# A change to a kernel

A Trainium2 kernel in raw Bass. Each change is traced through the code before it is run; then its result is given, and at the end why.

## The inputs

From the reference program:

~~~python
D_MODEL = 1024
BATCH = 1
SEQ = 256
DEPTH = 2
N_HEADS = 8
HEAD_DIM = 64
ATTN_WIDTH = 512
ROPE_DIM = 16
ROPE_THETA = 500000.0
IDX_HEADS = 8
IDX_DIM = 32
IDX_ROPE_DIM = 8
TOPK_MAX = 256
Q_BLOCK = 128
POOL_GROUPS = 4
POOL_GROUP_DIM = 128
POOL_WIDTH = 512
POOL_WINDOWS = (2, 4, 8, 16)
D_FF = 2816
N_EXPERTS = 8
TOP_K_EXPERTS = 2
D_FF_EXPERT = 3584
N_DENSE = (DEPTH + 1) // 2
N_MOE = DEPTH // 2
EPS = 1e-6
IN_SPLIT_SIZES = (ATTN_WIDTH, ATTN_WIDTH, ATTN_WIDTH, IDX_HEADS * IDX_DIM, IDX_DIM, IDX_HEADS, POOL_WIDTH, D_MODEL, D_MODEL)
IN_WIDTH = 4392
kernel_name = 'hybrid_dsa_pool_moe_block'
_drawn_inputs = setup_inputs
def setup_inputs(seed: int = 0) -> dict:
    key = jax.random.key(seed)
    ks = jax.random.split(key, 20)
    def nrm(k, shape, scale):
        return jax.random.normal(k, shape, jnp.float32) * scale
    return {
        'x': nrm(ks[0], (BATCH, SEQ, D_MODEL), 1.0),
        'mix_norm': 1.0 + nrm(ks[1], (DEPTH, D_MODEL), 0.02),
        'w_in': nrm(ks[2], (DEPTH, D_MODEL, IN_WIDTH), D_MODEL ** -0.5),
        'q_norm': 1.0 + nrm(ks[3], (DEPTH, HEAD_DIM), 0.02),
        'k_norm': 1.0 + nrm(ks[4], (DEPTH, HEAD_DIM), 0.02),
        'w_pool': nrm(ks[5], (DEPTH, POOL_GROUPS, POOL_GROUP_DIM, POOL_GROUP_DIM), POOL_GROUP_DIM ** -0.5),
        'pool_scale': 1.0 + nrm(ks[6], (DEPTH, POOL_WIDTH), 0.1),
        'w_attn_proj': nrm(ks[7], (DEPTH, ATTN_WIDTH, D_MODEL), ATTN_WIDTH ** -0.5),
        'w_pool_proj': nrm(ks[8], (DEPTH, POOL_WIDTH, D_MODEL), POOL_WIDTH ** -0.5),
        'w_out': nrm(ks[9], (DEPTH, D_MODEL, D_MODEL), D_MODEL ** -0.5),
        'ffn_norm': 1.0 + nrm(ks[10], (DEPTH, D_MODEL), 0.02),
        'dense_w1': nrm(ks[11], (N_DENSE, D_MODEL, D_FF), D_MODEL ** -0.5),
        'dense_w3': nrm(ks[12], (N_DENSE, D_MODEL, D_FF), D_MODEL ** -0.5),
        'dense_w2': nrm(ks[13], (N_DENSE, D_FF, D_MODEL), D_FF ** -0.5),
        'moe_router': nrm(ks[14], (N_MOE, D_MODEL, N_EXPERTS), D_MODEL ** -0.5),
        'moe_w1': nrm(ks[15], (N_MOE, N_EXPERTS, D_MODEL, D_FF_EXPERT), D_MODEL ** -0.5),
        'moe_w3': nrm(ks[16], (N_MOE, N_EXPERTS, D_MODEL, D_FF_EXPERT), D_MODEL ** -0.5),
        'moe_w2': nrm(ks[17], (N_MOE, N_EXPERTS, D_FF_EXPERT, D_MODEL), D_FF_EXPERT ** -0.5),
    }
def setup_inputs(seed=0):
    import zlib
    import numpy as np
    out = dict(_drawn_inputs(seed))
    spreads = {}
    factors = {'q_norm': 4.132, 'k_norm': 2.883}
    for name, (base, spread) in spreads.items():
        noise = np.random.default_rng([zlib.crc32(name.encode()), seed]).standard_normal(out[name].shape)
        drawn = base * np.exp(spread * noise) if base else spread * noise
        out[name] = __import__('jax').numpy.asarray(drawn.astype(out[name].dtype))
    for name, factor in factors.items():
        out[name] = (out[name] * factor).astype(out[name].dtype)
    return out
~~~

## The kernel

This version passes the check below. Parts that the changes do not touch are left out, as marked.

~~~python
from contextlib import ExitStack
import numpy as np
import concourse.bass as bass
from concourse import mybir
F32 = mybir.dt.float32
FR = mybir.dt.float32r
I32 = mybir.dt.int32
U32 = mybir.dt.uint32
ALU = mybir.AluOpType
ACT = mybir.ActivationFunctionType
AX = mybir.AxisListType
P = 128
D = 1024
S = 256
TT = S // P
KC = D // P
HEADS, HD, ROT = 8, 64, 16
AW = HEADS * HD
IH, IDIM, IROT = 8, 32, 8
IDXW = IH * IDIM + IDIM + IH
TOPK = 64
GROUPS = 4
WINDOWS = (2, 4, 8, 16)
FF = 2816
E = 8
FFE = 3584
EPS = 1e-6
NEG = -1e38
MARK = -3e38
MASKED = -1e30
THETA = 500000.0
SLOTS = 4
LOOK = SLOTS
LEAD = 2
FULL = 2048
HALF = 1024
NB_D = FF // 256
NB_E = FFE // 512
KC_D = FF // P
KC_E = FFE // P
ZCOL = [0, 512, 1024, 1832, 3368, 3880, 2344, 2856]
ZQ, ZK, ZV, ZU, ZGP, ZGA = 0, 1, 2, 3, 4, 6
NZ = 1 + len(ZCOL)
MIX_CHUNKS = 2 + 2 * len(ZCOL) + 4 + 4
DENSE0 = MIX_CHUNKS
LAYER1 = DENSE0 + 2 * NB_D + KC_D
MOE0 = LAYER1 + MIX_CHUNKS
JOB_CHUNKS = 4 * NB_E + KC_E
NJ = 12
FILL0 = 7
C_ID, C_TRI, C_NEG, C_IOTA, C_ONE = 0, 128, 256, 384, 512
C_COS, C_SIN, C_COSI, C_SINI = 640, 656, 672, 680
C_END = 688
def chunk_words(c):
    m = c - (LAYER1 if c >= LAYER1 else 0)
    if m < 2:
        return (KC // 2) * IDXW
    if DENSE0 + 2 * NB_D <= c < LAYER1:
        return HALF
    return FULL
def build(nc, A, out):
    with ExitStack() as ctx:
        def sb(name, shape, dt=F32, where=ctx):
            return where.enter_context(nc.sbuf_tensor(name, shape, dt))
        def sem(name):
            return ctx.enter_context(nc.semaphore(name))
        cst = sb("shape_constants", [P, C_END])
        pcol = sb("param_columns", [P, 40])
        gain = sb("qk_gain", [P, 2, 2, HD])
        st = sb("norm_stats", [P, 4, TT])
# ... lines 71 to 78 left out
        X = sb("x_residual", [P, TT, D])
        hThi = sb("hT_hi", [P, KC, S], FR)
        hTlo = sb("hT_lo", [P, KC, S], FR)
        ident = cst[:, C_ID:C_ID + P]
# ... lines 83 to 96 left out
        PT = sb("probsT", [P, 2, HEADS, P], F32, mixer)
# ... lines 98 to 102 left out
        L = sb("logits", [P, HEADS, S], F32, att)
# ... lines 104 to 128 left out
        xrlo = sb("x_rows_lo", [P, TT, D], FR, moe)
        hehi, helo = hThi[:, :, 0:P], hTlo[:, :, 0:P]
        hidMhi = sb("hiddenM_hi", [P, KC_E, P], FR, moe)
        hidMlo = sb("hiddenM_lo", [P, KC_E, P], FR, moe)
# ... lines 133 to 147 left out
        pick = sb("overflow_pick", [P, NJ - E, E], F32, moe)
        past = sb("past_first_job", [P, TT, E], F32, moe)
        rowe = sb("row_by_expert", [P, TT, E], F32, moe)
        rowc = sb("row_picked", [P, 2, TT, E], F32, moe)
        rowf = sb("row_of_choice_f", [P, 2 * TT], F32, moe)
        rowu = sb("row_of_choice", [P, 2 * TT], U32, moe)
        picke = sb("overflow_experts", [P, NJ - E, E], F32, moe)
        ssq = sb("sumsq_second_half", [P, TT], F32, moe)
# ... lines 156 to 160 left out
        ixf = sb("router_index_f", [P, TT, 8], F32, moe)
        m0 = sb("mask_first", [P, TT, E], F32, moe)
        m1 = sb("mask_second", [P, TT, E], F32, moe)
        pr = sb("gate_probs", [P, 4, TT], F32, moe)
        pm = sb("slot_of_token", [P, TT, E], F32, moe)
# ... lines 166 to 179 left out
        xslot = nc.dram_tensor("x_by_slot", (NJ * P, D), F32).ap()
        yslot = nc.dram_tensor("y_by_slot", (NJ * P, D), F32).ap()
        bank = [ctx.enter_context(nc.psum_tensor(f"bank{i}", [P, 512], F32)) for i in range(8)]
        s_x = [sem(f"x_half_loaded{i}") for i in range(2)]
        s_cst = sem("identity_loaded")
        s_cst2 = sem("constants_loaded")
        s_par = sem("params_loaded")
        s_gn = sem("gains_loaded")
        s_wrl = sem("router_loaded")
        s_pool = [sem(f"pool_weights_loaded{i}") for i in range(2)]
        s_ld = [sem(f"chunk_loaded{i}") for i in range(2 * SLOTS)]
        s_hi = sem("chunk_hi")
        s_lo = sem("chunk_lo")
        s_use = sem("chunk_used")
        s_prt = sem("paramsT_done")
        s_pcol = sem("param_columns_ready")
        s_sq = sem("sumsq_done")
        s_ms = sem("meansq_done")
        s_rms = sem("rms_done")
        s_rs = sem("rstd_ready")
        s_lgs = sem("logits_in_sbuf")
        s_gp = sem("pool_branch_gated")
        s_tr = sem("transposed")
        s_thi = sem("hT_hi_done")
        s_tlo = sem("hT_lo_done")
        s_za = sem("z_evac_act")
        s_idx = sem("index_ready")
        s_idxT = sem("indexT_done")
        s_idxs = sem("indexT_in_sbuf")
        s_dot = sem("index_dots_done")
        s_rel = sem("relu_done")
        s_sc = sem("scores_done")
        s_qms = sem("qk_meansq")
        s_qrm = sem("qk_rms")
        s_qk = sem("qk_roped")
        s_qkT = sem("qkT_done")
        s_qks = sem("qkT_in_sbuf")
        s_lg = sem("qk_products")
        s_mx = sem("row_max_ready")
        s_ex = sem("exp_done")
        s_pt = sem("probsT_done")
        s_pta = sem("probsT_evac_act")
        s_ptd = sem("probsT_evac_dve")
        s_pv = sem("pv_done")
        s_ao = sem("attn_out_ready")
        s_aT = sem("aT_done")
# ... lines 226 to 258 left out
        s_xn = sem("x_scaled")
        s_row = sem("rows_ready")
        s_xsc = sem("x_rows_in_slots")
        s_xg = sem("x_slots_loaded")
# ... lines 263 to 284 left out
        def _(sp):
            def load(c, parts, dyn=0):
                if not (isinstance(dyn, int) and c < SLOTS):
                    sp.wait_ge(s_lo, dyn * SLOTS + (c - SLOTS + 1))
                for dst, src in parts:
                    sp.dma_start(dst, src).then_inc(s_ld[c % SLOTS], 16)
            def k_halves(c, w, rows, col, width):
                t = raw[:, c % SLOTS, 0:4 * width].rearrange("p (k n) -> p k n", n=width)
                v = w[rows:rows + 512, col:col + width].rearrange("(k p) n -> p k n", p=P)
                return [(t[:, 0:2], v[:, 0:2]), (t[:, 2:4], v[:, 2:4])]
            def up_pair(c, w1, w3, half, col):
                t = raw[:, c % SLOTS, :].rearrange("p (k n) -> p k n", n=512)
                rows = slice(half * 512, half * 512 + 512)
                return [(t[:, :, 256 * j:256 * j + 256],
                         w[rows, col].rearrange("(k p) n -> p k n", p=P)) for j, w in enumerate((w1, w3))]
            def down_row(c, w2, row):
                t = raw[:, c % SLOTS, 0:HALF]
                return [(t[:, 512 * j:512 * j + 512], w2[row, 512 * j:512 * j + 512]) for j in range(2)]
            def mixer_loads(l, c):
# ... lines 304 to 309 left out
                def fill_one(c):
                    if FILL0 <= c < FILL0 + len(fill):
                        if c == FILL0:
                            for s in s_x:
                                sp.wait_ge(s, 16)
                        sp.dma_start(fill[c - FILL0], X[:, c % 2, :]).then_inc(s_xz, 16)
                fill = [xslot[P * j:P * j + P, :] for j in range(NJ)] + [yslot[P * j:P * j + P, :] for j in range(E - 1, NJ)]
                for q, col in enumerate(ZCOL):
                    for h in range(2):
                        load(c, k_halves(c, w, 512 * h, col, 512))
# ... lines 320 to 338 left out
            for l in range(2):
                base = l * LAYER1
                mixer_loads(l, base)
                if l == 0:
# ... lines 343 to 350 left out
            def up_chunk(m, e, g):
                t = raw8[m % 8].rearrange("p (k n) -> p k n", n=512)
                v = (w1, w3)[m % 4 // 2][bass.ds(e * D + (m % 2) * 512, 512), bass.ds(g * 512, 512)
                                         ].rearrange("(k p) n -> p k n", p=P)
                for j in range(2):
                    sp.dma_start(t[:, 2 * j:2 * j + 2], v[:, 2 * j:2 * j + 2]).then_inc(s_ld[m % 8], 16)
            def down_chunk(m, e, g):
                sp.dma_start(raw8[m % 8][:, 0:HALF], w2[bass.ds(e * FFE + g * 512 + (m % 4) * P, P), :]
                             ).then_inc(s_ld[m % 8], 32)
            def group(load_chunk, i, e, first, g, more=0):
                for k in range(4):
                    sp.wait_ge(s_lo, i * JOB_CHUNKS + more + (MOE0 + first + k - 8 + 1))
                    load_chunk(first + k, e, g)
            def job_loads(i, e):
                with sp.Fori(0, 2) as it:
                    for u in range(2):
                        group(up_chunk, i, e, 8 + 4 * u, it * 2 + (2 + u), it * 8)
                group(up_chunk, i, e, 24, 6)
                sp.wait_ge(s_xsc, 2 * TT * 16)
                sp.wait_ge(s_g, i * 2 + 2)
                sp.dma_start(xg[:], xslot[bass.ds(i * P + P, P), :]).then_inc(s_xg, 16)
                group(down_chunk, i, e, 28, 0)
                with sp.Fori(0, 3) as it:
                    for u in range(2):
                        group(down_chunk, i, e, 32 + 4 * u, it * 2 + (1 + u), it * 8)
            def store_y(i):
                sp.wait_ge(m_y, i * 2 + (LEAD + 2))
                sp.dma_start(yslot[bass.ds(i * P, P), :], ysb[:]).then_inc(s_ys, 16)
            def next_job(i, e):
                for g in range(2):
                    group(up_chunk, i, e, JOB_CHUNKS + 4 * g, g)
                store_y(i)
# ... lines 383 to 401 left out
            sp.wait_ge(s_ys, njobs * 16)
            sp.nop().then_inc(s_go, 1)
            for nh in range(2):
                for t in range(TT):
# ... lines 406 to 410 left out
        def _(pool):
# ... lines 412 to 423 left out
            pool.wait_ge(s_xz, (2 * NJ - E + 1) * 16)
            pool.wait_ge(s_row, 1)
            for c in range(2):
                for t in range(TT):
                    if c == 0:
                        pool.wait_ge(s_xn, t + 1)
                    pool.indirect_dma_start(xslot, bass.IndirectOffsetOnAxis(rowu[:, c * TT + t:c * TT + t + 1], 0),
                                            xn[:, t, :], None).then_inc(s_xsc, 16)
            pool.wait_ge(s_rg, 1)
# ... lines 433 to 439 left out
        def _(act):
            steps = [0]
            def chain(ins):
                steps[0] += 1
                ins.then_inc(s_act, 1)
                act.wait_ge(s_act, steps[0])
            def split(c, n, dyn=0):
                act.wait_ge(s_ld[c % SLOTS], dyn * 32 + 32 * (c // SLOTS + 1))
                if not (isinstance(dyn, int) and c < SLOTS):
                    act.wait_ge(s_use, dyn * SLOTS + (c - SLOTS + 1))
                act.activation(whi[:, c % SLOTS, 0:n], raw[:, c % SLOTS, 0:n], ACT.Copy).then_inc(s_hi, 1)
            def split_m(m, n, dyn):
                act.wait_ge(s_ld[m % 8], dyn * 32 + 32 * (m // 8 + 1 + (MOE0 // SLOTS if m % 8 < 4 else 0)))
                act.wait_ge(s_use, dyn * 8 + (MOE0 + m - SLOTS + 1))
                act.activation(whi[:, m % SLOTS, 0:n], raw8[m % 8][:, 0:n], ACT.Copy).then_inc(s_hi, 1)
            def ahead(c):
                split(c + LOOK, chunk_words(c + LOOK) if c + LOOK < MOE0 else FULL)
            def hT_hi(te, scale0, js=range(4)):
                for j in js:
                    act.wait_ge(s_tr, 4 * te + j + 1)
                    if scale0 is None:
                        act.activation(hThi[:, 2 * j:2 * j + 2, :], bank[j][:].rearrange("p (k t) -> p k t", t=S),
                                       ACT.Copy).then_inc(s_thi, 1)
                        continue
                    for q in range(2):
                        k = 2 * j + q
                        ins = act.activation(hThi[:, k, :], bank[j][:, q * S:q * S + S], ACT.Copy,
                                             scale=pcol[:, scale0 + k:scale0 + k + 1])
                    ins.then_inc(s_thi, 1)
            def norm(k):
                if k:
                    act.wait_ge(s_xd, 2 * k)
                for t in range(TT):
                    act.activation(xs[:, t, :], X[:, t, :], ACT.Square, accum_out=st[:, 0, t:t + 1]).then_inc(s_sq, 1)
                act.wait_ge(s_ms, k + 1)
                act.activation(st[:, 2, :], st[:, 1, :], ACT.Sqrt).then_inc(s_rms, 1)
            def squares(nh, acc):
                for t in range(TT):
                    act.activation(xs[:, t, 512 * nh:512 * nh + 512], X[:, t, 512 * nh:512 * nh + 512], ACT.Square,
                                   accum_out=acc[:, t:t + 1]).then_inc(s_sq, 1)
            def layer(l, c0):
                def evac(n):
                    act.wait_ge(s_use, c0 + 2 * n + 2)
                    for t in range(TT):
                        src = bank[4 + 2 * (n % 2) + t]
                        dst, src = (zi[:, t, :], src[:, 0:IDXW]) if n == 0 else (zb[:, n - 1, t, :], src[:])
                        act.activation(dst, src, ACT.Sigmoid if n > ZGP else ACT.Copy,
                                       scale=st[:, 3, t:t + 1]).then_inc(s_za, 1)
                def relu(t):
                    nk = P * (t + 1)
                    act.wait_ge(s_dot, 2 * l + t + 1)
                    if t:
                        act.wait_ge(s_sc, 2 * l + 1)
                    for j in range(4):
                        ins = act.activation(L[:, 2 * j:2 * j + 2, 0:nk],
                                             bank[j][:].rearrange("p (c s) -> p c s", s=S)[:, :, 0:nk],
                                             ACT.Relu, scale=IDIM ** -0.5)
                    ins.then_inc(s_rel, 1)
                def exps(t):
                    nk = P * (t + 1)
                    src = L if t else L0
                    dst = Pr if t else L0
                    act.wait_ge(s_mx, 2 * l + t + 1)
                    for h in range(HEADS):
                        ins = act.activation(dst[:, h, 0:nk], src[:, h, 0:nk], ACT.Exp, bias=sx[:, t, 1, h:h + 1],
                                             accum_out=sx[:, t, 2, h:h + 1])
                    ins.then_inc(s_ex, 1)
# ... lines 507 to 556 left out
                for j in range(2):
                    act.wait_ge(s_pp, 2 * l + j + 1)
                    for q in range(2):
                        g = 2 * j + q
                        ins = act.activation(pThi[:, g, :], bank[2 + j][:, q * S:q * S + S], ACT.Copy,
                                             scale=pcol[:, 32 + 4 * l + g:33 + 4 * l + g])
                    ins.then_inc(s_phi, 1)
                ahead(c + 15)
# ... lines 565 to 581 left out
                ahead(c + 20)
                hT_hi(3 * l + 1, None, (0, 1))
                ahead(c + 21)
                hT_hi(3 * l + 1, None, (2, 3))
                ahead(c + 22)
                ahead(c + 23)
                ahead(c + 24)
                hT_hi(3 * l + 2, 16 + 8 * l, (0, 1))
                if l == 0:
                    ahead(c + 25)
                else:
                    act.activation(sq0[:, 0:1], cst[:, C_ONE:C_ONE + 1], ACT.Sqrt)
                    act.wait_ge(s_xd, 5)
                    squares(0, st[:, 0, :])
                hT_hi(3 * l + 2, 16 + 8 * l, (2, 3))
                if l == 0:
                    norm(1)
            for name, r, n in (("mix_norm", 0, 16), ("ffn_norm", 16, 16), ("pool_scale", 32, 8)):
                act.dma_start(prow[r:r + n, :], A[name].rearrange("l (k p) -> (l k) p", p=P)).then_inc(s_par, 16)
            for j, name in enumerate(("q_norm", "k_norm")):
                v = nrow[:].rearrange("o (l j d) -> o l j d", l=2, j=2)
                for l in range(2):
                    act.dma_start(v[:, l, j], A[name][l:l + 1, :]).then_inc(s_gn, 16)
            act.wait_ge(s_cst, 16)
            act.activation(sq0[:, 0:1], ident[:, 0:1], ACT.Copy)
            act.wait_ge(s_pcol, 1)
            hT_hi(0, 0, (0, 1))
            split(0, chunk_words(0))
            hT_hi(0, 0, (2, 3))
            for c in range(1, LOOK):
                split(c, chunk_words(c))
            norm(0)
            act.wait_ge(s_wrl, 16)
            act.activation(wrhi[:], wr[:], ACT.Copy).then_inc(s_wrh, 1)
            layer(0, 0)
            def silu_d(b, q):
                act.wait_ge(s_use, b * 2 + (DENSE0 + 2))
                for t in range(TT):
                    ins = act.activation(hsD[:, q, t, :], bank[4 + 2 * q + t][:, 0:256], ACT.Silu,
                                         scale=st[:, 3, t:t + 1])
                ins.then_inc(s_si, 1)
            def hid_hi_d(b, q):
                act.wait_ge(s_ft, b + 1)
                act.activation(hidDhi[:, bass.ds(b * 2, 2), :] if not isinstance(b, int) else hidDhi[:, 2 * b:2 * b + 2, :],
                               bank[q][:].rearrange("p (k t) -> p k t", t=S), ACT.Copy).then_inc(s_fhi, 1)
            ahead(DENSE0)
            act.wait_ge(s_rs, 2)
            silu_d(0, 0)
# ... lines 630 to 642 left out
            hid_hi_d(NB_D - 1, (NB_D - 1) % 2)
            c = DENSE0 + 2 * NB_D
            with act.Fori(0, 4) as it:
                for k in range(SLOTS):
                    split(c + k + LOOK, HALF, it)
            ahead(c + 16)
            ahead(c + 17)
            ahead(c + 18)
            hT_hi(3, 8, (0, 1))
            ahead(c + 19)
            hT_hi(3, 8, (2, 3))
            ahead(c + 20)
            norm(2)
            ahead(c + 21)
            layer(1, LAYER1)
            act.wait_ge(s_xd, 6)
            for t in range(TT):
                act.activation(xrhi[:, t, :], X[:, t, :], ACT.Copy).then_inc(s_xr, 1)
            squares(1, ssq)
            act.wait_ge(s_ms, 4)
            act.activation(st3[:, 2, 0:TT], st3[:, 1, 0:TT], ACT.Sqrt).then_inc(s_rms, 1)
            ahead(LAYER1 + MIX_CHUNKS - 1)
            def gathered_hi(i):
                for j in range(2):
                    act.wait_ge(s_g, i * 2 + (j + 1))
                    for q in range(4):
                        k = 4 * j + q
                        ins = act.activation(hehi[:, k, :], bank[2 + j][:, q * P:q * P + P], ACT.Copy,
                                             scale=pcol[:, 24 + k:25 + k])
                    ins.then_inc(s_ghi, 1)
            gathered_hi(0)
            act.nop().then_inc(m_y, LEAD)
            act.nop().then_inc(s_ys, 16)
            act.activation(silu0[:, 1:2], cst[:, C_ONE:C_ONE + 1], ACT.Exp)
            act.wait_ge(s_gd, 1)
            act.activation(pr[:, 1, :], pr[:, 0, :], ACT.Exp).then_inc(s_ge, 1)
            act.wait_ge(s_tab, 1)
            final = act.value_load(tabi[0:1, 14:15], min_val=E - 1, max_val=NJ - 2)
            act.activation(silu0[:, 0:1], cst[:, C_ONE:C_ONE + 1], ACT.Silu)
            act.activation(identR[:], ident, ACT.Copy).then_inc(s_idr, 1)
            act.wait_ge(s_rsj, 1)
            def job(i, last=False):
                j8 = i * (JOB_CHUNKS // 8)
                def silu_m(b, first):
                    act.wait_ge(s_use, i * JOB_CHUNKS + b * 4 + (MOE0 + 2))
                    if not first:
                        act.wait_ge(m_ft, i * NB_E + b)
                    act.activation(hsM[:], bank[4][:], ACT.Silu, scale=rs[:, 0:1]).then_inc(m_si, 1)
                def hid_hi_m(b, q):
                    act.wait_ge(m_ft, i * NB_E + b + 1)
                    dst = hidMhi[:, 4 * b:4 * b + 4, :] if isinstance(b, int) else hidMhi[:, bass.ds(b * 4, 4), :]
                    act.activation(dst, bank[q][:].rearrange("p (k t) -> p k t", t=P), ACT.Copy).then_inc(m_fhi, 1)
                def up_block(p, n, more=0, dyn=0, first=False):
# ... lines 696 to 744 left out
        def _(pe):
            def three(dst, ahi, alo, bhi, blo, start, stop):
                pe.matmul(dst, ahi, bhi, start=start, stop=False)
                pe.matmul(dst, ahi, blo, start=False, stop=False)
                return pe.matmul(dst, alo, bhi, start=False, stop=stop)
            def weights(c, n, width):
                s = c % SLOTS
                return [t[:, s, 0:n * width].rearrange("p (k n) -> p k n", n=width) for t in (whi, wlo)]
            def chunk(c, dst, ahi, alo, k0, width, start, stop, dyn=0, tiles=TT, n=4, between=None, rows=None):
                pe.wait_ge(s_hi, dyn * SLOTS + c + 1)
                bhi, blo = weights(c, n, width)
                for t in range(tiles):
                    if t == 1 and between is not None:
                        between()
                    for part, (a, b) in enumerate(((ahi, bhi), (alo, bhi), (ahi, blo))):
                        if t == 0 and part < 2 and rows is not None:
                            pe.wait_ge(rows[part], rows[2])
# ... lines 762 to 768 left out
            def transposes_hT(src, js=range(4)):
                for j in js:
                    for q in range(2):
                        for t in range(TT):
                            ins = pe.transpose(bank[j][:, q * S + t * P:q * S + t * P + P], src(2 * j + q, t), ident)
                    ins.then_inc(s_tr, 1)
            def x_T(k, n):
                if k:
                    pe.wait_ge(s_xd, 2 * k - 1 + n)
                transposes_hT(lambda kc, t: X[:, t, kc * P:kc * P + P], (2 * n, 2 * n + 1))
            def layer(l, c0, first=None):
                def z_block(n, half, between=None):
                    w = IDXW if n == 0 else 512
                    if half == 0 and n >= 2:
                        pe.wait_ge(s_za, 2 * NZ * l + 2 * (n - 1))
                    rows = (s_thi, s_tlo, 12 * l + 2 + 2 * half) if n == 0 else None
                    chunk(c0 + 2 * n + half, [bank[4 + 2 * (n % 2) + t][:, 0:w] for t in range(TT)], hThi, hTlo,
                          4 * half, w, half == 0, half == 1, between=between, rows=rows)
                def dots(t):
                    nk = P * (t + 1)
                    for hc in range(2):
                        for r in range(4):
                            rows = slice(32 * r, 32 * r + 32)
                            ins = pe.matmul(bank[r][:, hc * S:hc * S + nk], qiT[rows, hc, t * P:t * P + P],
                                            kiT[rows, 0:nk], start=True, stop=True)
                    ins.then_inc(s_dot, 1)
                def qk(t):
                    nk = P * (t + 1)
                    for hp in range(4):
                        for p in range(2):
                            rows = slice(64 * p, 64 * p + 64)
                            dst = bank[2 * p + hp // 2][:, (hp % 2) * S:(hp % 2) * S + S] if t else \
                                bank[p][:, hp * P:hp * P + P]
                            ins = pe.matmul(dst, qT[rows, hp, t * P:t * P + P], kT[rows, hp, 0:nk],
                                            start=True, stop=True)
                    ins.then_inc(s_lg, 1)
                def probs_T(t, j):
                    for q in range(2):
                        for h in range(4):
                            src = Pr[:, 4 * q + h, j * P:j * P + P] if t else L0[:, 4 * q + h, :]
                            ins = pe.transpose(bank[2 * ((t + j) % 2) + q][:, h * P:h * P + P], src, ident)
                        ins.then_inc(s_pt, 1)
                def pv(t):
                    for h in range(HEADS):
                        i = (h % 2) * 4 + h // 2
                        for j in range(t + 1):
                            ins = pe.matmul(bank[4 + t][:, h * HD:h * HD + HD], PT[:, j, i, :] if t else PT0[:, i, :],
                                            zb[:, ZV, j, h * HD:h * HD + HD], start=(j == 0), stop=(j == t))
                    ins.then_inc(s_pv, 1)
# ... lines 818 to 884 left out
                def attn_T():
                    pe.wait_ge(s_ao, 2 * (l + 1))
                    for j in range(2):
                        for q in range(2):
                            for t in range(TT):
                                k = 2 * j + q
                                ins = pe.transpose(bank[2 + j][:, q * S + t * P:q * S + t * P + P],
                                                   ao[:, t, k * P:k * P + P], ident)
                        ins.then_inc(s_aT, 1)
                def m_T(n):
                    pe.wait_ge(s_m, 2 * l + n + 1)
                    transposes_hT(lambda kc, t: zb[:, ZGA + kc // 4, t, (kc % 4) * P:(kc % 4) * P + P], (2 * n, 2 * n + 1))
# ... lines 897 to 915 left out
                chunk(c + 3, [bank[6 + t][:] for t in range(TT)], aThi, aTlo, 0, 512, True, True, between=lambda: m_T(0))
                chunk(c + 4, [bank[4 + t][:] for t in range(TT)], hThi, hTlo, 0, 512, True, False, between=lambda: m_T(1),
                      rows=(s_thi, s_tlo, 12 * l + 6))
                chunk(c + 5, [bank[6 + t][:] for t in range(TT)], hThi, hTlo, 0, 512, True, False)
# ... lines 920 to 935 left out
            def hiddenT_d(b, q):
                pe.wait_ge(s_hm, b + 1)
                for f in range(2):
                    for t in range(TT):
                        ins = pe.transpose(bank[q][:, f * S + t * P:f * S + t * P + P],
                                           hsD[:, q, t, f * P:f * P + P], ident)
                ins.then_inc(s_ft, 1)
            def block_d(b, q, c, dyn, prev=True, prev2=True, between=None):
                dst = [bank[4 + 2 * q + t][:] for t in range(TT)]
                chunk(c, dst, hThi, hTlo, 0, 512, True, False, dyn, between=between,
                      rows=None if prev else (s_thi, s_tlo, 10))
                if prev:
                    if prev2:
                        pe.wait_ge(s_flo, b - 2 + LEAD)
                    hiddenT_d(b - 1, 1 - q)
                chunk(c + 1, dst, hThi, hTlo, 4, 512, False, True, dyn, rows=None if prev else (s_thi, s_tlo, 12))
# ... lines 952 to 982 left out
            def keep_busy(n, b):
                for _ in range(n):
                    pe.matmul(bank[b][:], aThi[:, 0, 0:P], aThi[:, 0:2, :], start=True, stop=True)
# ... lines 986 to 1037 left out
            def job(i, last=False):
                jd = JOB_CHUNKS // SLOTS
                def hiddenT_m(b, q):
                    pe.wait_ge(m_hm, i * NB_E + b + 1)
                    for f in range(4):
                        ins = pe.transpose(bank[q][:, f * P:f * P + P], hsM[:, f * P:f * P + P], ident)
                    ins.then_inc(m_ft, 1)
                def up_block(b, dyn, q, first=False):
                    for j in range(2):
                        if not first:
                            pe.wait_ge((m_si, m_hm)[j], i * NB_E + b)
                        for h in range(2):
                            rows = (s_ghi, s_glo, i * 2 + (h + 1)) if first and j == 0 else None
                            chunk(MOE0 + 2 * j + h, [bank[4 + j][:]], hehi, helo, 4 * h, 512, h == 0, h == 1, dyn, tiles=1,
                                  rows=rows)
                        if j == 0 and not first:
                            pe.wait_ge(m_flo, i * NB_E + b - 2 + LEAD)
                            hiddenT_m(b - 1, 1 - q)
# ... lines 1056 to 1069 left out
                for k in range(KC_E):
# ... lines 1071 to 1078 left out
                    pe.wait_ge(s_hi, i * JOB_CHUNKS + c + 1)
                    for part, (h, w) in enumerate(((hidMhi, whi), (hidMlo, whi), (hidMhi, wlo))):
                        if part == 2:
                            pe.wait_ge(s_lo, i * JOB_CHUNKS + c + 1)
# ... lines 1083 to 1099 left out
        def _(dve):
            steps = [0]
            def chain(ins):
                steps[0] += 1
                ins.then_inc(s_dve, 1)
                dve.wait_ge(s_dve, steps[0])
            def split(c, n, dyn=0):
                dve.wait_ge(s_hi, dyn * SLOTS + c + 1)
                s = c % SLOTS
                dve.tensor_tensor(wlo[:, s, 0:n], raw[:, s, 0:n], whi[:, s, 0:n], ALU.subtract).then_inc(s_lo, 1)
            def split_m(m, n, dyn):
                dve.wait_ge(s_hi, dyn * 8 + (MOE0 + m + 1))
                dve.tensor_tensor(wlo[:, m % SLOTS, 0:n], raw8[m % 8][:, 0:n], whi[:, m % SLOTS, 0:n],
                                  ALU.subtract).then_inc(s_lo, 1)
            def ahead(c):
                split(c + LOOK, chunk_words(c + LOOK) if c + LOOK < MOE0 else FULL)
            def hT_lo(te, scale0, js=range(4)):
                for j in js:
                    dve.wait_ge(s_thi, 4 * te + j + 1)
                    if scale0 is None:
                        dve.tensor_tensor(hTlo[:, 2 * j:2 * j + 2, :], bank[j][:].rearrange("p (k t) -> p k t", t=S),
                                          hThi[:, 2 * j:2 * j + 2, :], ALU.subtract).then_inc(s_tlo, 1)
                        continue
                    for q in range(2):
                        k = 2 * j + q
                        ins = dve.scalar_tensor_tensor(hTlo[:, k, :], bank[j][:, q * S:q * S + S],
                                                       pcol[:, scale0 + k:scale0 + k + 1], hThi[:, k, :],
                                                       ALU.mult, ALU.subtract)
                    ins.then_inc(s_tlo, 1)
            def rsqrt(r, rms, ms, t):
                chain(dve.reciprocal(r, rms))
                chain(dve.tensor_tensor(t, r, r, ALU.mult))
                chain(dve.tensor_tensor(t, t, ms, ALU.mult))
                chain(dve.tensor_scalar(t, t, -0.5, 1.5, ALU.mult, ALU.add))
                chain(dve.tensor_tensor(r, r, t, ALU.mult))
            def norm(k):
                dve.wait_ge(s_sq, TT * (k + 1))
                chain(dve.tensor_scalar(st[:, 1, :], st[:, 0, :], 1.0 / D, EPS, ALU.mult, ALU.add))
                dve.nop().then_inc(s_ms, 1)
                dve.wait_ge(s_rms, k + 1)
                rsqrt(st[:, 3, :], st[:, 2, :], st[:, 1, :], st[:, 0, :])
                dve.nop().then_inc(s_rs, 1)
            def rope(v, half, cos, sin, tmp):
                x1, x2 = v[:, :, :, 0:half], v[:, :, :, half:2 * half]
                dve.tensor_tensor(tmp[0], x1, cos, ALU.mult)
                dve.tensor_tensor(tmp[1], x2, sin, ALU.mult)
                dve.tensor_tensor(tmp[2], x2, cos, ALU.mult)
                chain(dve.tensor_tensor(tmp[3], x1, sin, ALU.mult))
                dve.tensor_tensor(x1, tmp[0], tmp[1], ALU.subtract)
                return dve.tensor_tensor(x2, tmp[2], tmp[3], ALU.add)
            def table(off, half, heads):
                v = cst[:, off:off + TT * half].rearrange("p (t o d) -> p t o d", t=TT, o=1)
                return v.broadcast_to([P, TT, heads, half])
            def layer(l, c0):
# ... lines 1154 to 1156 left out
                def tmps(heads, half):
                    n = TT * heads * half
                    return [flat[:, i * n:i * n + n].rearrange("p (t h d) -> p t h d", t=TT, h=heads) for i in range(4)]
                def scores(t):
# ... lines 1161 to 1170 left out
                    chain(dve.tensor_tensor(d, d, cst[:, C_NEG:C_NEG + P], ALU.add))
                    dve.nop().then_inc(s_sc, 1)
                def top8():
                    for t in range(TT):
                        ins = dve.max(m8[:, t, :], work_t[t])
                    chain(ins)
                    for t in range(TT):
                        ins = dve.match_replace(work_t[t], m8[:, t, :], work_t[t], MARK)
                    chain(ins)
                def gain_of(b):
                    g = gain[:, l, b:b + 1, :].broadcast_to([P, TT * HEADS, HD])
                    v = zb[:, b].rearrange("p t (h d) -> p (t h) d", d=HD)
                    chain(dve.tensor_tensor(v, v, g, ALU.mult))
                def rope_of(b):
                    v = zb[:, b].rearrange("p t (h d) -> p t h d", d=HD)
                    return rope(v, ROT // 2, table(C_COS, ROT // 2, HEADS), table(C_SIN, ROT // 2, HEADS),
                                tmps(HEADS, ROT // 2))
                def mask_logits(t):
                    nk = P * (t + 1)
                    src = L[:] if t else L0
                    dve.wait_ge(s_lgs, 6 * l + 2 + 4 * t)
                    ma = madd[:, t * P:t * P + nk].rearrange("p (o s) -> p o s", o=1).broadcast_to([P, HEADS, nk])
                    chain(dve.tensor_tensor(src, src, ma, ALU.add))
                def row_max(t):
                    chain(dve.tensor_reduce(sx[:, t, 0, :], L[:] if t else L0, AX.X, ALU.max))
                    dve.tensor_scalar(sx[:, t, 1, :], sx[:, t, 0, :], -1.0, None, ALU.mult).then_inc(s_mx, 1)
                def gate_pool(nh):
                    dve.wait_ge(s_use, c0 + 2 * NZ + nh + 1)
                    for t in range(TT):
                        v = zb[:, ZGP + nh, t]
                        ins = dve.tensor_tensor(v, v, bank[6 + t][:], ALU.mult)
                    ins.then_inc(s_gp, 1)
                def merge(nh):
                    dve.wait_ge(s_use, c0 + 2 * NZ + 3 + nh)
                    ga, gp = zb[:, ZGA + nh], zb[:, ZGP + nh]
                    for t in range(TT):
                        ins = dve.tensor_tensor(ga[:, t], ga[:, t], bank[4 + 2 * nh + t][:], ALU.mult)
                    chain(ins)
                    dve.tensor_tensor(ga, ga, gp, ALU.add).then_inc(s_m, 1)
                def add_out(nh):
                    dve.wait_ge(s_use, c0 + MIX_CHUNKS - 1 + nh)
                    if l == 0 and nh == 0:
                        dve.wait_ge(s_xz, (2 * NJ - E + 1) * 16)
                    for t in range(TT):
                        v = X[:, t, 512 * nh:512 * nh + 512]
                        ins = dve.tensor_tensor(v, v, bank[4 + 2 * nh + t][:], ALU.add)
                    ins.then_inc(s_xd, 1)
# ... lines 1218 to 1234 left out
                chain(dve.tensor_tensor(flat, zq, zq, ALU.mult))
                chain(dve.tensor_reduce(hs32[:, 2, :], flat.rearrange("p (g d) -> p g d", d=HD), AX.X, ALU.add))
                chain(dve.tensor_scalar(hs32[:, 0, :], hs32[:, 2, :], 1.0 / HD, EPS, ALU.mult, ALU.add))
                dve.nop().then_inc(s_qms, 1)
                ahead(c + 6)
                dve.wait_ge(s_qrm, l + 1)
# ... lines 1241 to 1265 left out
                for j in range(2):
                    dve.wait_ge(s_phi, 2 * l + j + 1)
                    for q in range(2):
                        g = 2 * j + q
                        ins = dve.scalar_tensor_tensor(pTlo[:, g, :], bank[2 + j][:, q * S:q * S + S],
                                                       pcol[:, 32 + 4 * l + g:33 + 4 * l + g], pThi[:, g, :],
                                                       ALU.mult, ALU.subtract)
                    ins.then_inc(s_plo, 1)
# ... lines 1274 to 1299 left out
                hT_lo(3 * l + 1, None, (0, 1))
                merge(1)
                ahead(c + 20)
                hT_lo(3 * l + 1, None, (2, 3))
                ahead(c + 21)
                ahead(c + 22)
                ahead(c + 23)
                add_out(0)
                ahead(c + 24)
                hT_lo(3 * l + 2, 16 + 8 * l, (0, 1))
                add_out(1)
                if l == 0:
                    ahead(c + 25)
                hT_lo(3 * l + 2, 16 + 8 * l, (2, 3))
                if l == 0:
                    norm(1)
            for s in (s_flo, m_flo):
                dve.nop().then_inc(s, LEAD)
            dve.wait_ge(s_prt, 1)
            dve.tensor_copy(pcol[:], bank[6][:, 0:40]).then_inc(s_pcol, 1)
            dve.wait_ge(s_pcol, 1)
            hT_lo(0, 0, (0, 1))
            split(0, chunk_words(0))
            hT_lo(0, 0, (2, 3))
            split(1, chunk_words(1))
            for c in range(2, LOOK):
                split(c, chunk_words(c))
            norm(0)
            dve.wait_ge(s_wrh, 1)
            dve.tensor_tensor(wrlo[:], wr[:], wrhi[:], ALU.subtract).then_inc(s_wrh, 1)
            layer(0, 0)
            def mul_d(b, q):
                dve.wait_ge(s_si, b + 1)
                for t in range(TT):
                    ins = dve.scalar_tensor_tensor(hsD[:, q, t, :], bank[4 + 2 * q + t][:, 256:512],
                                                   st[:, 3, t:t + 1], hsD[:, q, t, :], ALU.mult, ALU.mult)
                ins.then_inc(s_hm, 1)
            def hid_lo_d(b, q):
                dve.wait_ge(s_fhi, b + 1)
                hi, lo = (x[:, 2 * b:2 * b + 2, :] if isinstance(b, int) else x[:, bass.ds(b * 2, 2), :]
                          for x in (hidDhi, hidDlo))
                dve.tensor_tensor(lo, bank[q][:].rearrange("p (k t) -> p k t", t=S), hi, ALU.subtract).then_inc(s_flo, 1)
            ahead(DENSE0)
# ... lines 1343 to 1361 left out
            def add_down(nh):
                for t in range(TT):
                    v = X[:, t, 512 * nh:512 * nh + 512]
                    ins = dve.tensor_tensor(v, v, bank[4 + 2 * t + nh][:], ALU.add)
                ins.then_inc(s_xd, 1)
# ... lines 1367 to 1371 left out
            hT_lo(3, 8, (0, 1))
            dve.wait_ge(s_use, LAYER1)
            add_down(1)
            ahead(c + 19)
# ... lines 1376 to 1378 left out
            ahead(c + 21)
            layer(1, LAYER1)
            dve.wait_ge(s_rt, 1)
            dve.tensor_copy(lgT, bank[4][0:E, 0:S]).then_inc(s_lt, 1)
# ... lines 1383 to 1392 left out
            for t in range(TT):
                dve.tensor_scalar(m0[:, t, :], iota8, ixf[:, t, 0:1], None, ALU.is_equal)
                ins = dve.tensor_scalar(m1[:, t, :], iota8, ixf[:, t, 1:2], None, ALU.is_equal)
            chain(ins)
            chain(dve.tensor_tensor(tmp8[:], m0[:], m1[:], ALU.add))
            dve.nop().then_inc(s_mk, 1)
            def rows_lo(t):
                dve.wait_ge(s_xr, t + 1)
                dve.tensor_tensor(xrlo[:, t, :], X[:, t, :], xrhi[:, t, :], ALU.subtract).then_inc(s_xrl, 1)
# ... lines 1402 to 1414 left out
            chain(dve.scalar_tensor_tensor(ms2, st[:, 0, :], 1.0 / D, ms2, ALU.mult, ALU.add))
            dve.nop().then_inc(s_ms, 1)
            over, cum, rank, one8 = (ov[:, i, :] for i in range(4))
            nq = NJ - E
            dve.wait_ge(s_pos, 2)
            dve.tensor_scalar(over, bank[7][:, 0:E], float(P), None, ALU.is_gt)
            chain(dve.memset(one8, 1.0))
            chain(dve.tensor_tensor_scan(cum, one8, over, 0.0, ALU.mult, ALU.add))
            chain(dve.tensor_tensor(rank, cum, over, ALU.mult))
            dve.tensor_copy(tabf[:, 0:E], iota8)
            dve.memset(tabf[:, NJ:14], 0.0)
            dve.tensor_scalar(tabf[:, 14:15], cum[:, E - 1:E], float(E - 1), None, ALU.add)
            dve.tensor_scalar(tabf[:, 15:16], cum[:, E - 1:E], float(E), None, ALU.add)
            number = cst[:, C_IOTA + 1:C_IOTA + 1 + nq].rearrange("p (q o) -> p q o", o=1).broadcast_to([P, nq, E])
            chain(dve.tensor_tensor(pick[:], ov[:, 2:3, :].broadcast_to([P, nq, E]), number, ALU.is_equal))
            iotas = cst[:, C_IOTA:C_IOTA + E].rearrange("p (o e) -> p o e", o=1)
            dve.tensor_tensor(picke[:], pick[:], iotas.broadcast_to([P, nq, E]), ALU.mult)
            dve.tensor_scalar(past[:], pm[:], float(P), None, ALU.is_ge)
            dve.scalar_tensor_tensor(rowe[:], iotas.broadcast_to([P, TT, E]), float(P), pm[:], ALU.mult, ALU.add)
            chain(dve.scalar_tensor_tensor(one8, iota8, -1.0, rank, ALU.mult, ALU.add))
            dve.tensor_reduce(tabf[:, E:NJ], picke[:], AX.X, ALU.add)
            chain(dve.tensor_scalar(one8, one8, float(E - 2), float(P), ALU.add, ALU.mult))
            chain(dve.tensor_tensor(past[:], past[:], ov[:, 3:4, :].broadcast_to([P, TT, E]), ALU.mult))
            dve.tensor_copy(tabi[:], tabf[:]).then_inc(s_tab, 1)
            chain(dve.tensor_tensor(rowe[:], rowe[:], past[:], ALU.add))
            for c, m in enumerate((m0, m1)):
                ins = dve.tensor_tensor(rowc[:, c], m[:], rowe[:], ALU.mult)
            chain(ins)
            chain(dve.tensor_reduce(rowf[:], rowc[:].rearrange("p c t e -> p (c t) e"), AX.X, ALU.add))
            dve.tensor_copy(rowu[:], rowf[:]).then_inc(s_row, 1)
            def gates():
                dve.wait_ge(s_ge, 1)
                chain(dve.tensor_scalar(pr[:, 2, :], pr[:, 1, :], 1.0, None, ALU.add))
                chain(dve.reciprocal(pr[:, 2, :], pr[:, 2, :]))
                chain(dve.tensor_tensor(pr[:, 3, :], pr[:, 1, :], pr[:, 2, :], ALU.mult))
            def gathered_lo(i):
                for j in range(2):
                    dve.wait_ge(s_ghi, i * 2 + (j + 1))
                    for q in range(4):
                        k = 4 * j + q
                        ins = dve.scalar_tensor_tensor(helo[:, k, :], bank[2 + j][:, q * P:q * P + P],
                                                       pcol[:, 24 + k:25 + k], hehi[:, k, :], ALU.mult, ALU.subtract)
                    ins.then_inc(s_glo, 1)
            gathered_lo(0)
            dve.wait_ge(s_r0, 1)
            chain(dve.tensor_scalar(st3[:, 1:3, TT:TT + 1], bank[6][:, 16:18].rearrange("p (a o) -> p a o", o=1), EPS, None, ALU.max))
            rsqrt(st3[:, 3, :], st3[:, 2, :], st3[:, 1, :], st3[:, 0, :])
            dve.nop().then_inc(s_rs, 1)
            dve.tensor_copy(rs[:], st3[:, 3, TT:TT + 1]).then_inc(s_rsj, 1)
            dve.tensor_tensor(pr[:, 0, :], pr[:, 0, :], st3[:, 3, 0:TT], ALU.mult).then_inc(s_gd, 1)
            split(LAYER1 + MIX_CHUNKS - 1 + LOOK, FULL)
            gates()
            dve.wait_ge(s_tab, 1)
            final = dve.value_load(tabi[0:1, 14:15], min_val=E - 1, max_val=NJ - 2)
            def last_rows():
                row = rowf[:].rearrange("p (c t) -> p c t", t=TT)
                chain(dve.tensor_scalar(lbase[:], tabf[:, 14:15], float(P), None, ALU.mult))
                chain(dve.tensor_scalar(lrel[:], row, lbase[:], None, ALU.subtract))
                dve.tensor_tensor(lpos[:], lrel[:, 0, :], lrel[:, 1, :], ALU.max)
                chain(dve.tensor_scalar(lin[:], lrel[:], 0.0, None, ALU.is_ge))
                for t in range(TT):
                    ins = dve.tensor_scalar(selR[:, t, :], cst[:, C_IOTA:C_IOTA + P], lpos[:, t:t + 1], None, ALU.is_equal)
                ins.then_inc(s_sel, 1)
            def last_gates():
                row = rowf[:].rearrange("p (c t) -> p c t", t=TT)
                for c in range(2):
                    ins = dve.tensor_tensor(lrow[:, c, :], row[:, 1 - c, :], row[:, c, :], ALU.subtract)
                dve.tensor_tensor(egate[:], pr[:, 2:4, :], lin[:], ALU.mult)
                chain(ins)
                chain(dve.tensor_tensor(lrow[:], lrow[:], lin[:], ALU.mult))
                chain(dve.tensor_tensor(lrow[:], lrow[:], row, ALU.add))
                dve.tensor_copy(rowg[:], lrow[:].rearrange("p c t -> p (c t)")).then_inc(s_rg, 1)
                chain(dve.tensor_tensor(lgate[:], egate[:, 0, :], egate[:, 1, :], ALU.add))
                chain(dve.tensor_tensor(egate[:], pr[:, 2:4, :], egate[:], ALU.subtract))
            def job(i, last=False):
                j8 = i * (JOB_CHUNKS // 8)
                def mul_m(b):
                    dve.wait_ge(m_si, i * NB_E + b + 1)
                    dve.wait_ge(s_use, i * JOB_CHUNKS + b * 4 + (MOE0 + 4))
                    dve.scalar_tensor_tensor(hsM[:], bank[5][:], rs[:, 0:1], hsM[:], ALU.mult, ALU.mult).then_inc(m_hm, 1)
                def hid_lo_m(b, q):
                    dve.wait_ge(m_fhi, i * NB_E + b + 1)
                    dve.tensor_tensor(hidMlo[:, 4 * b:4 * b + 4, :], bank[q][:].rearrange("p (k t) -> p k t", t=P),
                                      hidMhi[:, 4 * b:4 * b + 4, :], ALU.subtract).then_inc(m_flo, 1)
                def up_block(b, n):
                    m = 4 * b + LOOK
                    split_m(m, n, j8)
                    split_m(m + 1, n, j8)
                    if b:
                        hid_lo_m(b - 1, (b - 1) % 2)
                    split_m(m + 2, n, j8)
                    mul_m(b)
                    split_m(m + 3, n, j8)
# ... lines 1508 to 1546 left out
def shape_constants():
# ... lines 1548 to 1561 left out
    band = np.zeros((GROUPS, S, S))
    for g, w in enumerate(WINDOWS):
        for t in range(S):
            band[g, max(0, t - w + 1):t + 1, t] = 1.0 / min(t + 1, w)
# ... lines 1566 to 1568 left out
_INS = ["x", "mix_norm", "w_in", "q_norm", "k_norm", "w_pool", "pool_scale", "w_attn_proj", "w_pool_proj", "w_out",
        "ffn_norm", "dense_w1", "dense_w3", "dense_w2", "moe_router", "moe_w1", "moe_w3", "moe_w2"]
def kernel(**inputs):
    import concourse.bacc as _bacc
    from concourse.bass_utils import run_bass_kernel_spmd as _run
    nc = _bacc.Bacc("TRN2", target_bir_lowering=False, num_devices=1)
    arrays = {f"in_{n}": np.ascontiguousarray(inputs[n]) for n in _INS}
    arrays["in_consts"], arrays["in_pool_band"] = shape_constants()
    A = {n[3:]: nc.dram_tensor(n, a.shape, mybir.dt.from_np(a.dtype), kind="ExternalInput").ap()
         for n, a in arrays.items()}
    o = nc.dram_tensor("out_0", (1, S, D), F32, kind="ExternalOutput").ap()
    build(nc, A, o)
    r = _run(nc, [arrays], core_ids=[0])
    return r.results[0]["out_0"]
~~~

## The check

Each version is built for the chip and then run in the instruction-level simulator with its race detector on. The run must end, and the outputs must be finite and agree with the reference within bounds. A version can fail by a data race, a semaphore race, a deadlock, NaN or inf, wrong values, a read of memory that it has not written, or a refusal by the build. The simulator fills memory that was never written with NaN and refuses most reads of bytes that still belong to an earlier tile.

## Change 1, to the kernel above

~~~diff
--- before.py
+++ after.py
@@ -605,7 +605,7 @@
             act.wait_ge(s_cst, 16)
             act.activation(sq0[:, 0:1], ident[:, 0:1], ACT.Copy)
             act.wait_ge(s_pcol, 1)
-            hT_hi(0, 0, (0, 1))
+            hT_hi(0, 0, (0,))
             split(0, chunk_words(0))
             hT_hi(0, 0, (2, 3))
             for c in range(1, LOOK):
@@ -661,7 +661,6 @@
             squares(1, ssq)
             act.wait_ge(s_ms, 4)
             act.activation(st3[:, 2, 0:TT], st3[:, 1, 0:TT], ACT.Sqrt).then_inc(s_rms, 1)
-            ahead(LAYER1 + MIX_CHUNKS - 1)
             def gathered_hi(i):
                 for j in range(2):
                     act.wait_ge(s_g, i * 2 + (j + 1))
@@ -671,6 +670,7 @@
                                              scale=pcol[:, 24 + k:25 + k])
                     ins.then_inc(s_ghi, 1)
             gathered_hi(0)
+            ahead(LAYER1 + MIX_CHUNKS - 1)
             act.nop().then_inc(m_y, LEAD)
             act.nop().then_inc(s_ys, 16)
             act.activation(silu0[:, 1:2], cst[:, C_ONE:C_ONE + 1], ACT.Exp)
@@ -1318,6 +1318,11 @@
             dve.wait_ge(s_prt, 1)
             dve.tensor_copy(pcol[:], bank[6][:, 0:40]).then_inc(s_pcol, 1)
             dve.wait_ge(s_pcol, 1)
+            dve.wait_ge(s_tr, 2)
+            for q in range(2):
+                ins = dve.tensor_scalar(hThi[:, 2 + q, :], bank[1][:, q * S:q * S + S], pcol[:, 2 + q:3 + q], None, ALU.mult)
+            ins.then_inc(s_thi, 1)
+            dve.wait_ge(s_thi, 2)
             hT_lo(0, 0, (0, 1))
             split(0, chunk_words(0))
             hT_lo(0, 0, (2, 3))
@@ -1436,12 +1441,6 @@
             chain(dve.tensor_scalar(one8, one8, float(E - 2), float(P), ALU.add, ALU.mult))
             chain(dve.tensor_tensor(past[:], past[:], ov[:, 3:4, :].broadcast_to([P, TT, E]), ALU.mult))
             dve.tensor_copy(tabi[:], tabf[:]).then_inc(s_tab, 1)
-            chain(dve.tensor_tensor(rowe[:], rowe[:], past[:], ALU.add))
-            for c, m in enumerate((m0, m1)):
-                ins = dve.tensor_tensor(rowc[:, c], m[:], rowe[:], ALU.mult)
-            chain(ins)
-            chain(dve.tensor_reduce(rowf[:], rowc[:].rearrange("p c t e -> p (c t) e"), AX.X, ALU.add))
-            dve.tensor_copy(rowu[:], rowf[:]).then_inc(s_row, 1)
             def gates():
                 dve.wait_ge(s_ge, 1)
                 chain(dve.tensor_scalar(pr[:, 2, :], pr[:, 1, :], 1.0, None, ALU.add))
@@ -1456,6 +1455,12 @@
                                                        pcol[:, 24 + k:25 + k], hehi[:, k, :], ALU.mult, ALU.subtract)
                     ins.then_inc(s_glo, 1)
             gathered_lo(0)
+            chain(dve.tensor_tensor(rowe[:], rowe[:], past[:], ALU.add))
+            for c, m in enumerate((m0, m1)):
+                ins = dve.tensor_tensor(rowc[:, c], m[:], rowe[:], ALU.mult)
+            chain(ins)
+            chain(dve.tensor_reduce(rowf[:], rowc[:].rearrange("p c t e -> p (c t) e"), AX.X, ALU.add))
+            dve.tensor_copy(rowu[:], rowf[:]).then_inc(s_row, 1)
             dve.wait_ge(s_r0, 1)
             chain(dve.tensor_scalar(st3[:, 1:3, TT:TT + 1], bank[6][:, 16:18].rearrange("p (a o) -> p a o", o=1), EPS, None, ALU.max))
             rsqrt(st3[:, 3, :], st3[:, 2, :], st3[:, 1, :], st3[:, 0, :])
~~~

### Trace

1. The hunks in order.
- ACT prologue: `hT_hi(0, 0, (0, 1))` becomes `(0,)`, so ACT drops its j=1 write of `hThi[:, 2:4]` from bank 1 and one `s_thi` increment.
- ACT, MoE entry: `ahead(LAYER1 + MIX_CHUNKS - 1)` moves behind `gathered_hi(0)`; it touches `s_ld`, `s_use`, `whi`, `s_hi`.
- DVE prologue: a new `s_tr` wait of 2, two `tensor_scalar` writes of `hThi[:, 2]` and `hThi[:, 3]` from bank 1, one `s_thi` increment, and a `s_thi` wait of 2.
- DVE, MoE entry: the block from `rowe` to `rowu` with `s_row` moves behind `gathered_lo(0)`.

2. Values and legality of the new DVE pair. For q=0 and q=1 it reads bank 1 columns 0:256 and 256:512 with `pcol[:, 2:3]` and `pcol[:, 3:4]`, as the ACT loop did for k=2 and k=3. VectorE may read PSUM, and the output is SBUF. DVE already writes `hTlo`, also FR. `pcol` is complete through `dve.wait_ge(s_pcol, 1)`. Bank 1 is complete at `s_tr` 2, since PE increments it once per j in order. ACT reads bank 0 meanwhile, a different bank.

3. Total of `s_thi`: formerly ACT gave 4 in this prologue. Now ACT gives 3 (j=0,2,3) and DVE 1, so the total stays 4 and later thresholds such as `12 * l + 6` keep their values. No wait is starved: DVE needs `s_tr` 2 and then ACT's j=0.

4. What does a value of 2 mean now? Formerly one FIFO engine made all the increments, so 2 meant j=0 and j=1. Now ACT runs j=0, `split(0)`, j=2, j=3, while DVE runs j=1. `split(0)` waits for `s_ld[0]` at 32 only; c=0 is below SLOTS, so it has no `s_use` wait. Then `act.wait_ge(s_tr, 3)` asks for PE's third transpose group. No printed ACT line waits for DVE's j=1 write. With the third transpose available, ACT j=0 plus ACT j=2 makes `s_thi` 2 with DVE's increment outstanding.

5. Who relies on that 2? PE's first z block has `rows = (s_thi, s_tlo, 12 * l + 2 + 2 * half)`, giving 2 at l=0, half=0. In `chunk`, part 0 at t=0 waits on `rows[0]` alone, and that product takes k0 = 0 with n=4, so it covers `hThi[:, 2:4]`. The `s_tlo` wait comes only at part 1. `s_hi` 1 comes from ACT. On the schedule of step 4, PE could read k=2 and 3 before DVE wrote them.

6. Does DVE's own wait close this? `dve.wait_ge(s_thi, 2)` is meant to cover both ACT j=0 and its own pair before `hT_lo(0, 0, (0, 1))`. Any two increments include ACT j=0, because ACT is FIFO, so `hT_lo` j=0 is sound. For j=1 the count can again be ACT j=0 plus ACT j=2, and the Trainium skill says that consecutive DVE instructions without a semaphore can read stale tails. This wait does not name its producer either.

7. Could PE hold its third transpose behind the first wait? `x_T(0, 1)` has no `s_xd` wait for k=0. Its call is in left-out lines, as is the use of `first` in `layer`. If it were passed as `between` of chunk 0, the PE wait of 2 would precede `s_tr` 3 and only ACT j=0 and DVE j=1 could meet it. No printed line shows this for layer 0, so this closing stays unproved. The `s_thi` 4 wait at half 1 needs all four increments and is sound.

8. The moved ACT split is for chunk MOE0+3: it waits for `s_use` at MOE0. `gathered_hi(0)` waits for `s_g` 1 and 2. DVE consumes this split's `s_hi` only after `gathered_lo(0)`, which needs `s_ghi`, now issued earlier. PE's expert chunks come behind `s_ghi`. No printed cycle arises; `gather` is left out.

9. The moved row block reads `rowe`, `past`, `m0`, `m1`, and no line of `gathered_lo` writes them. `past` is completed by its `chain`. `rowu` feeds Pool after `s_row`; `rowf` is read later in `last_rows`. SP's `s_xsc` wait stands behind job 0's up groups. `chain` counts in issue order, so its thresholds agree. Only a dependence of left-out `gather` on `s_row` would hang, and nothing printed suggests one.

10. Weighing: the two MoE moves close on printed lines apart from `gather`. The prologue split gives `s_thi` two unordered producers while thresholds of 2 on PE and DVE still intend particular increments. That fault is possible on a schedule rather than certain in timing, yet a detector that follows order would meet it at the first block. The forecast is a semaphore race, with the resulting early read of `hThi[:, 2:4]` behind it; the unseen placement of `x_T(0, 1)` is the main doubt.

Verdict before the run: it fails with a semaphore race (chance of passing: 20 in 100).

### Result

The version failed with a semaphore race.

~~~text
SemaphoreRace: DVE (I-6485) waits for semaphore $129 hT_hi_done >= 2, which can be met by Activation (I-1289) (incremented it to 1), DVE (I-6483) (incremented it to 2) and also by Activation (I-1289) (incremented it to 1), Activation (I-1294) (incremented it to 3), Activation (I-1297) (incremented it to 4): on hardware the wait may pass after either.
~~~

## Trying a fix

Steps 4 and 6 found this: the DVE wait on `s_thi` for 2 can count DVE I-6483, or ACT I-1294 or I-1297 in its place, after ACT I-1289. The repair must order ACT j=0, DVE j=1, ACT j=2, which also covers PE's wait in step 5.

~~~diff
--- before.py
+++ after.py
@@ -608,4 +608,5 @@
             hT_hi(0, 0, (0,))
             split(0, chunk_words(0))
+            act.wait_ge(s_thi, 2)
             hT_hi(0, 0, (2, 3))
             for c in range(1, LOOK):
@@ -1320,4 +1321,5 @@
             dve.wait_ge(s_pcol, 1)
             dve.wait_ge(s_tr, 2)
+            dve.wait_ge(s_thi, 1)
             for q in range(2):
                 ins = dve.tensor_scalar(hThi[:, 2 + q, :], bank[1][:, q * S:q * S + S], pcol[:, 2 + q:3 + q], None, ALU.mult)
~~~

The new DVE wait puts its increment after ACT j=0, and the new ACT wait puts j=2 and j=3 after DVE's increment, so counts 1 and 2 each have one meaning and the total stays 4. Neither wait needs a later event of the other engine, so no cycle arises. What remains is a second fault in the two moves at the MoE entry, where left-out lines decide, or a rounding difference in DVE's FR write. Chance of passing: 85 in 100.

The patched version passed the check.

The pass confirms that the waits close the race. The ACT wait alone orders j=2 and j=3 after both counted increments. The added `dve.wait_ge(s_thi, 1)` is more order than that needs, and gives up the overlap of ACT j=0 with DVE's pair. Neither wait was tested alone, and neither MoE move was. The result leaves open how a chip behaves, since the patched version was not run on one.

## Why change 1 failed

The deciding rule is the check's own: for a wait for at least a count, an increment that the wait did not count, and that may fill the count in place of one that it counted, must be ordered after the wait, or after the increments that it counted. Before the change ACT alone incremented `s_thi` here, in FIFO order, so 2 meant j=0 and j=1.

Harm on a chip is unclear. DVE has three instructions between writing `hThi[:, 3]` and reading it. PE, however, waits for the same 2 before using `hThi[:, 2:4]`. Had that wait stood before PE's third transpose group, ACT I-1294 would be ordered after DVE I-6483, and the DVE wait would be safe. The message says that it is not, so the place of `x_T(0, 1)` does not protect PE. Whether another left-out line holds PE until DVE has written is not shown.

The trace in hindsight. The forecast was right. Steps 4 and 6 decided it: step 4 found the count that ACT alone can fill, and step 6 carried that to the DVE wait the message names. Step 5 put the PE wait first, which the message does not report. Step 6 leans on stale reads between consecutive DVE instructions, but the k=0, 1 and 2 instructions of `hT_lo` stand between the write of k=3 and its read, and the Trainium skill says that one intervening DVE op removes that hazard. The result answers step 7: the third transpose group is not held behind PE's wait of 2. Step 7 rested on the left-out placement of `x_T(0, 1)`, and steps 8 and 9 on left-out `gather`. The patched version keeps both MoE moves, and passes with them.

To carry over. When one of several increments of a counting semaphore moves to another engine, check each threshold: another increment of the old engine may fill the count in its place, unless that increment is ordered after the wait or after the increments that the wait counts.
